# A change to a kernel

A Trainium2 kernel in Tile. Each change is traced through the code before it is run; then its result is given, and at the end why.

## The inputs

From the reference program:

~~~python
D_MODEL = 1024
BATCH = 1
SEQ = 128
DEPTH = 2
DEC_BATCH = 1
DEC_SEQ = 256
PAST_LEN = 128
GRID_W = 64
HEAD_DIM = 64
N_MOD = 9
D_FF = 2816
FFN_RES = 0.5
H_A = 8
NA_ROWS = 8
NA_COLS = 16
NA_KEY_COLS = 2 * NA_COLS
C_B = 512
CONV_W = 3
C_POOL = 512
POOL_WINDOWS = (2, 4, 8, 16)
N_POOL = 4
HQ_D = 8
HKV_D = 2
GQA_GROUP = HQ_D // HKV_D
ROPE_BASE = 10000.0
Q_BLOCK = 128
N_EVEN = (DEPTH + 1) // 2
N_ODD = DEPTH // 2
EVEN_IN = 3 * H_A * HEAD_DIM + 3 * C_B
EVEN_MIX = H_A * HEAD_DIM + C_B
ODD_IN = C_POOL + (HQ_D + 2 * HKV_D) * HEAD_DIM
ODD_MIX = C_POOL + HQ_D * HEAD_DIM
RMS_EPS = 1e-6
NEG_INF = -1e30
kernel_name = "hybrid_diffusion_prefix_trunk_step"
_drawn_inputs = setup_inputs
def setup_inputs(seed: int = 0) -> dict:
    key = jax.random.key(seed)
    ks = jax.random.split(key, 32)
    D = D_MODEL
    def nrm(k, shape, s):
        return jax.random.normal(k, shape, jnp.float32) * s
    return {
        "x_prompt": nrm(ks[0], (BATCH, SEQ, D), 1.0),
        "x_sample": nrm(ks[1], (DEC_BATCH, DEC_SEQ, D), 1.0),
        "cache_a_k": nrm(ks[2], (DEC_BATCH, N_EVEN, H_A, PAST_LEN, HEAD_DIM), 1.0),
        "cache_a_v": nrm(ks[3], (DEC_BATCH, N_EVEN, H_A, PAST_LEN, HEAD_DIM), 1.0),
        "cache_d_k": nrm(ks[4], (DEC_BATCH, N_ODD, HKV_D, PAST_LEN, HEAD_DIM), 1.0),
        "cache_d_v": nrm(ks[5], (DEC_BATCH, N_ODD, HKV_D, PAST_LEN, HEAD_DIM), 1.0),
        "c": nrm(ks[6], (DEC_BATCH, D), 1.0),
        "c_ctx": nrm(ks[7], (D,), 1.0),
        "mod_w": nrm(ks[8], (DEPTH, D, N_MOD * D), 0.5 * D ** -0.5),
        "mod_b": nrm(ks[9], (DEPTH, N_MOD * D), 0.01),
        "norm_w": 1.0 + nrm(ks[10], (DEPTH, 6, D), 0.05),
        "ffn_w1": nrm(ks[11], (DEPTH, 2, D, 2 * D_FF), D ** -0.5),
        "ffn_w2": nrm(ks[12], (DEPTH, 2, D_FF, D), D_FF ** -0.5),
        "ev_w_in": nrm(ks[13], (N_EVEN, D, EVEN_IN), D ** -0.5),
        "ev_rpb": nrm(ks[14], (N_EVEN, H_A, 2 * NA_ROWS - 1, 2 * NA_COLS - 1), 0.1),
        "ev_conv_w": nrm(ks[15], (N_EVEN, CONV_W, C_B), CONV_W ** -0.5),
        "ev_conv_b": nrm(ks[16], (N_EVEN, C_B), 0.01),
        "ev_w_out": nrm(ks[17], (N_EVEN, EVEN_MIX, D), EVEN_MIX ** -0.5),
        "od_w_in": nrm(ks[18], (N_ODD, D, ODD_IN), D ** -0.5),
        "od_pool_w": nrm(ks[19], (N_ODD, N_POOL, C_POOL // N_POOL, C_POOL // N_POOL), (C_POOL // N_POOL) ** -0.5),
        "od_pool_scale": 1.0 + nrm(ks[20], (N_ODD, C_POOL), 0.05),
        "od_q_norm": 1.0 + nrm(ks[21], (N_ODD, HEAD_DIM), 0.05),
        "od_k_norm": 1.0 + nrm(ks[22], (N_ODD, HEAD_DIM), 0.05),
        "od_w_out": nrm(ks[23], (N_ODD, ODD_MIX, D), ODD_MIX ** -0.5),
    }
def setup_inputs(seed=0):
    import zlib
    import numpy as np
    out = dict(_drawn_inputs(seed))
    spreads = {}
    factors = {'cache_a_k': 2.936,
     'cache_d_k': 5.179,
     'cache_d_v': 4.203,
     'mod_b': 2.866,
     'ev_rpb': 8.0,
     'ev_conv_b': 8.0,
     'od_pool_scale': 4.589,
     'od_q_norm': 8.0}
    for name, (base, spread) in spreads.items():
        noise = np.random.default_rng([zlib.crc32(name.encode()), seed]).standard_normal(out[name].shape)
        drawn = base * np.exp(spread * noise) if base else spread * noise
        out[name] = __import__('jax').numpy.asarray(drawn.astype(out[name].dtype))
    for name, factor in factors.items():
        out[name] = (out[name] * factor).astype(out[name].dtype)
    return out
~~~

## The kernel

This version passes the check below. Parts that the changes do not touch are left out, as marked.

~~~python
from contextlib import ExitStack, contextmanager
import numpy as np
import concourse.bacc as bacc
import concourse.bass as bass
import concourse.tile as tile
from concourse import mybir
from concourse.bass_utils import run_bass_kernel_spmd
from concourse.masks import make_identity
F32 = mybir.dt.float32
F32R = mybir.dt.float32r
BF16 = mybir.dt.bfloat16
I32 = mybir.dt.int32
# ... lines 13 to 15 left out
P = 128
D = 1024
KC = D // P
NT = 3
TOK = NT * P
NF = 22
EPS = 1e-6
RS = -0.5
GRID_W = 64
# ... lines 25 to 30 stand in the diff
        nc = self.nc
        pool = lambda name, bufs=1, **kw: ctx.enter_context(tc.tile_pool(name=name, bufs=bufs, **kw))
        self.cp = pool("const")
        self.sp = pool("small", 2)
        self.wp = pool("weights")
        self.pp = pool("psum", 1, space=bass.MemoryType.PSUM)
        self.dp = pool("scratch", 1, space=bass.MemoryType.DRAM)
        self.uid = 0
        const = lambda name, shape: self.cp.tile(shape, F32, tag=name, name=name)
        cc = const("cc", [P, KC, 2])
        nc.scalar.dma_start(cc, io["cond"])
# ... lines 42 to 48 stand in the diff
        nc.gpsimd.dma_start(self.mbT, io["mod_bT"])
        self.sel = const("sel", [P, 2])
# ... lines 51 to 66 stand in the diff
    def name(self, s):
        self.uid += 1
        return f"{s}_{self.uid}"
    def psum(self, bank):
        return self.pp.tile([P, 512], F32, tag=f"B{bank}", name=self.name(f"psB{bank}"))
    def acc_banks(self, t):
        return [self.psum(2 + 2 * t), self.psum(3 + 2 * t)]
    def start_stream(self, order):
        self.order = order
        self.index = {k: i for i, k in enumerate(order)}
        assert len(self.index) == len(order)
        self.loaded = 0
        self.raw = {}
        self.halves = {}
        self.half_list = [(i, h) for i, k in enumerate(order) if k[0] != "mod" for h in range(2)]
        n = [i for i, k in enumerate(order) if k[0] == "w1"][:3]
        self.half_list[:6] = [(i, h) for h in range(2) for i in n]
        self.half_pos = {ih: n for n, ih in enumerate(self.half_list)}
        self.half_alloc = {}
        self.prepped = 0
        self.live = set()
        self.current = None
        self.top = 0
    def unit_src(self, key):
        kind = key[0]
        if kind == "mod":
            return self.io["mod_w"][key[1], key[2]], 2048
        if kind in ("w1", "w2"):
            return self.io["ffn_" + kind][key[1], key[2]], 2048
        ap = self.io[kind][key[1]]
        return ap, ap.shape[-1]
    def load_upto(self, i):
        while self.loaded <= min(i, len(self.order) - 1) and len(self.raw) < RAW_BUFS:
            src, n = self.unit_src(self.order[self.loaded])
            raw = self.wp.tile([P, 2048], F32, tag="raw", name=self.name("raw"), bufs=RAW_BUFS)
            self.nc.sync.dma_start(raw[:, :n], src)
            self.raw[self.loaded] = (raw, n)
            self.loaded += 1
    def prep(self, count, defer=False):
        nc = self.nc
        later = []
        for _ in range(count):
            if self.prepped == len(self.half_list):
                break
            ih = self.half_list[self.prepped]
            i, h = ih
            special = ih in self.half_alloc
            self.load_upto(i)
            if i not in self.raw:
                break
            if not special:
                if len(self.live) == HALF_BUFS:
                    break
                self.live.add(ih)
            raw, n = self.raw[i]
            n2 = n // 2
            src = raw[:, h * n2 : (h + 1) * n2]
            if special:
                hi, lo = self.half_alloc.pop(ih)()
            else:
                hi = self.wp.tile([P, 1024], F32R, tag="whi", name=self.name("whi"), bufs=HALF_BUFS)
                lo = self.wp.tile([P, 1024], F32R, tag="wlo", name=self.name("wlo"), bufs=HALF_BUFS)
            hi, lo = hi[:, :n2], lo[:, :n2]
            nc.scalar.copy(hi, src)
            sub = lambda lo=lo, src=src, hi=hi: nc.vector.tensor_tensor(lo, src, hi.bitcast(F32), ALU.subtract)
            if defer:
                later.append(sub)
            else:
                sub()
            self.halves[ih] = (hi, lo)
            if h == 1:
                del self.raw[i]
            self.prepped += 1
        return later
    def spare_half(self):
# ... lines 142 to 148 left out
    def half(self, key, h, ahead=HALF_BUFS - 1, hold=False):
        i = self.use(key)
        if self.current is not None:
            self.live.discard(self.current)
        need = self.half_pos[(i, h)] + 1 - self.prepped
        self.prep(max(0, need))
        assert (i, h) in self.halves, (key, h)
        self.prep(max(0, self.half_pos[(i, h)] + 1 + ahead - self.prepped))
        self.current = None if hold else (i, h)
        return self.halves.pop((i, h))
    def release(self, key, h):
        self.live.discard((self.index[key], h))
    def mod_begin(self, r, bank):
        if r % 3 == 2:
            self.mod_aux = self.sp.tile([P, 512], F32, tag="maux", name=self.name("maux"), bufs=1)
            self.nc.gpsimd.dma_start(self.mod_aux, self.io["mod_aux"][r // 3])
    def mod_pe(self, key, bank):
        _, r, u = key
        i = self.use(key)
        self.load_upto(i)
        raw, _ = self.raw.pop(i)
        if u == 0:
            self.mod_begin(r, bank)
            self.mod_ps = self.psum(bank)
        for kk in range(2):
            k = 2 * u + kk
            for g in range(4):
                self.nc.tensor.matmul(
                    self.mod_ps[32 * g : 32 * g + 32, 0:256], self.csT[:, k, :],
                    raw[:, kk * D + 256 * g : kk * D + 256 * (g + 1)],
                    start=(k == 0), stop=(k == KC - 1),
                )
    def mod_unit(self, key, bank):
        self.mod_pe(key, bank)
        if key[2] == 3:
            self.mod_rows(key[1])
            self.mod_finish(key[1], bank)
    def mod_dve(self, key, bank):
        nc = self.nc
        _, r, u = key
        i = self.index[key]
        def piece(kk, c):
            def run():
                if kk == c == 0:
                    self.use(key)
                    self.load_upto(i)
                    if u == 0:
                        self.mod_begin(r, bank)
                        self.mod_acc = self.cp.tile([P, 2, D], F32, tag="macc", name=self.name("macc"))
                k = 2 * u + kk
                w = self.raw[i][0][:, kk * D : (kk + 1) * D]
                acc, sc = self.mod_acc[:, c, :], self.csT[:, k, c : c + 1]
                if k == 0:
                    nc.vector.tensor_scalar(acc, w, sc, None, op0=ALU.mult)
                else:
                    nc.vector.scalar_tensor_tensor(acc, w, sc, acc, op0=ALU.mult, op1=ALU.add)
                if kk == c == 1:
                    del self.raw[i]
            return run
        def reduce():
            self.mod_ps = self.psum(bank)
            for c in range(2):
                for g in range(4):
                    nc.tensor.matmul(
                        self.mod_ps[32 * g : 32 * g + 32, 0:256], self.ones[:, c, :],
                        self.mod_acc[:, c, 256 * g : 256 * (g + 1)], start=(c == 0), stop=(c == 1),
                    )
# ... lines 216 to 229 stand in the diff
    def mod_rows(self, r):
        self.mod_row = self.sp.tile([P, 256], F32, tag="mrow", name=self.name("mrow"), bufs=1)
        if r % 3 < 2:
            self.nc.vector.tensor_copy(self.mod_row, self.mod_ps[:, 0:256])
        else:
            self.nc.vector.tensor_tensor(self.mod_row, self.mod_ps[:, 0:256], self.mod_aux[:, 0:256], ALU.add)
    def mod_finish(self, r, bank):
        nc = self.nc
        s, kind = divmod(r, 3)
        rows = self.mod_row
        if kind < 2:
            tp = self.psum(bank)
            for j in range(2):
                nc.tensor.transpose(tp[:, j * P : (j + 1) * P], rows[:, j * P : (j + 1) * P], self.ident)
            res = self.mod_vec(kind)
            for j in range(2):
                src = tp[:, j * P : (j + 1) * P].rearrange("p (g c) -> p c g", c=32)[:, 0:2, :]
                dst = res.rearrange("p c (g j) -> p c g j", j=2)[:, :, :, j]
                per = lambda v: v.rearrange("p (g j) -> p g j", j=2)[:, :, j].unsqueeze(1).to_broadcast([P, 2, 4])
                nc.vector.tensor_tensor(dst, src, per(self.mbT[:, s, kind, :]), ALU.add)
                if kind == 1:
                    nc.vector.tensor_tensor(dst, dst, per(self.nwT[:, s, :]), ALU.mult)
            (self.shift if kind == 0 else self.scale)[s] = res
        else:
            half = 1.0 if s in (1, 4) else 0.5
            nc.vector.scalar_tensor_tensor(rows, rows, half, self.mod_aux[:, 256:512], op0=ALU.mult, op1=ALU.mult)
            scr = self.dp.tile([2, 4, 256], F32, tag="gscr", name=self.name("gscr"), bufs=2)
            for c in range(2):
                nc.gpsimd.dma_start(scr[c], rows.rearrange("(g c) n -> g c n", c=32)[:, c, :])
            gate = self.cp.tile([P, 2, D], F32, tag="gate", name=self.name("gate"))
            nc.gpsimd.dma_start(
                gate.rearrange("p c d -> p (c d)"),
                scr.rearrange("c g n -> (c g n)").partition_broadcast(P),
            )
            self.gates[s] = gate
# ... lines 265 to 285 left out
    def squares(self, srcs):
        ss = self.sp.tile([P, 2], F32, tag="ss2", name=self.name("ss2"), bufs=4)
        for h in range(2):
            self.square(srcs[h], ss[:, h : h + 1])
        return ss
    def square(self, src, ss):
        junk = self.cp.tile([P, 512], BF16, tag="junk", name=self.name("junk"))
        self.nc.scalar.activation(junk, src, AF.Square, scale=1.0 / 32.0, accum_out=ss)
    def post_steps(self, t, acc, s):
        square, gating, rstd, update = self.post_parts(t, acc, s)
# ... lines 296 to 298 left out
    def post_parts(self, t, acc, s):
# ... lines 300 to 304 left out
        def square(h):
            if "ss" not in st:
                st["ss"] = self.sp.tile([P, 2], F32, tag="ss2", name=self.name("ss2"), bufs=4)
            self.square(acc[h], st["ss"][:, h : h + 1])
        def gating(h):
            if "tmp" not in st:
                st["tmp"] = self.cp.tile([P, D], F32, tag="ptmp", name=self.name("ptmp"))
            nc.vector.scalar_tensor_tensor(st["tmp"][:, cols[h]], acc[h], RS, gate[:, cond, cols[h]],
                                           op0=ALU.mult, op1=ALU.mult)
        def rstd():
            st["z"] = self.rstd_of(st["ss"][:, 0:1], ss2=st["ss"][:, 1:2])
        def update():
            for h in range(2):
                xs = self.x[:, t, cols[h]]
                nc.vector.scalar_tensor_tensor(xs, st["tmp"][:, cols[h]], st["z"], xs, op0=ALU.mult, op1=ALU.add)
        return square, gating, rstd, update
    def stat_steps(self, t):
        nc = self.nc
        st = {}
        def squares():
# ... lines 325 to 332 stand in the diff
        return squares, rstd, scale
    def transpose_x(self, xn, banks):
        tp = [self.psum(b) for b in banks]
        for k in range(KC):
            self.nc.tensor.transpose(tp[k // 4][:, (k % 4) * P : (k % 4 + 1) * P], xn[:, k * P : (k + 1) * P],
                                     self.ident)
        return tp
    def evac_steps(self, t, tp, s):
# ... lines 341 to 343 left out
        def modulate():
            st["tmp"] = [self.sp.tile([P, 4, P], F32, tag=f"xtmp{q}", name=self.name("xtmp"), bufs=1)
                         for q in range(2)]
            for c in range(4):
                nc.vector.tensor_scalar(
                    st["tmp"][0][:, c, :], tp[0][:, c * P : (c + 1) * P],
                    self.scale[s][:, cond, c : c + 1], self.shift[s][:, cond, c : c + 1],
                    op0=ALU.mult, op1=ALU.add,
# ... lines 352 to 362 left out
    def split(self, hi, lo, src, defer=False):
# ... lines 364 to 366 left out
    def order_begin(self):
        self.ordered = ExitStack()
        self.ordered.enter_context(self.tc.manual_schedule())
    def order_end(self):
        self.ordered.close()
    def mm3(self, out, ah, al, bh, bl, first, last):
        nc = self.nc
        nc.tensor.matmul(out, ah, bh, start=first, stop=False)
        nc.tensor.matmul(out, ah, bl, start=False, stop=False)
        nc.tensor.matmul(out, al, bh, start=False, stop=last)
    def down(self, s, keys, nchunk, act, special, nmain, pieces):
        nc = self.nc
        acc = [self.acc_banks(t) for t in range(NT)]
        units = [k for k in keys if k[0] != "mod"]
        chunks = [(k, h) for k in units for h in range(2)]
        for c, al in special.items():
            self.half_alloc[(self.index[chunks[c][0]], chunks[c][1])] = al
        def emit(t, c, w, last):
            wh, wl = w
            ah, al = act(c)
            for h in range(2):
                self.mm3(
                    acc[t][h], ah[:, t * P : (t + 1) * P], al[:, t * P : (t + 1) * P],
                    wh[:, h * 512 : (h + 1) * 512], wl[:, h * 512 : (h + 1) * 512], c == 0, last,
                )
        pieces += [f for k in keys if k[0] == "mod" for f in self.mod_dve(k, 0)]
        for c in range(nmain):
            w = self.half(*chunks[c], ahead=4)
            for t in range(NT):
                emit(t, c, w, False)
            self.emit_pieces(pieces, -(-len(pieces) // max(1, nmain - 3 - c)))
        while pieces:
            self.emit_pieces(pieces, 2)
        tail = list(range(nmain, nchunk))
        ws = {}
        for c in tail:
            ws[c] = self.half(*chunks[c], ahead=min(4, nchunk - 1 - c), hold=True)
            emit(0, c, ws[c], c == tail[-1])
        if s == 5:
            for t in range(NT):
                for c in tail if t else ():
                    emit(t, c, ws[c], c == tail[-1])
# ... lines 409 to 415 left out
        squares, rstd, scale = self.stat_steps(0)
        squares(), rstd()
        xn = scale()
# ... lines 419 to 426 left out
        gating, rstd, update = self.post_steps(1, acc[1], s)
# ... lines 428 to 430 left out
        squares, rstd, scale = self.stat_steps(1)
# ... lines 432 to 436 left out
        xn1 = scale()
# ... lines 438 to 440 left out
        def rest(early, late, fill):
# ... lines 442 to 444 left out
            square, gate, rstd, update = self.post_parts(2, acc[2], s)
            modulate1()
            gate(1), split1(0), square(0), gate(0), split1(1), square(1)
            rstd()
            later = self.prep(1, defer=True)
# ... lines 450 to 452 left out
            squares, rstd, scale = self.stat_steps(2)
            squares(), rstd()
            xn2 = scale()
            early(0)
            finish = early(1)
            modulate2, split2 = self.evac_steps(2, self.transpose_x(xn2, (4, 5)), s + 1)
            modulate2(), split2(0), split2(1)
            if finish:
                finish()
            early(2)
            late()
        return rest
    def ffn(self, s, p1, p2, fill, rest):
        tc, nc = self.tc, self.nc
        es = ExitStack()
        units = [k for k in p1 if k[0] != "mod"]
        if s == 0:
# ... lines 470 to 476 stand in the diff
        def g_of(f):
            j = f // 3
            if j not in groups:
                if j < 7:
                    groups[j] = (big(), big())
                else:
                    groups[j] = tuple(fp.tile([P, TOK], F32R, tag=n, name=self.name(n)) for n in ("ghz", "glz"))
            c0 = (f % 3) * TOK
            return [b[:, c0 : c0 + TOK] for b in groups[j]]
        def sil_tile():
            return fp.tile([P, TOK], F32, tag="sil", name=self.name("sil"), bufs=2)
        def gate_up(f, pg, pu, cols):
# ... lines 489 to 491 left out
            nc.scalar.activation(sil[:, :n], pg[:, :n], AF.Silu)
            gt = fp.tile([P, TOK], F32, tag="gt", name=self.name("gt"), bufs=2)
            nc.vector.tensor_tensor(gt[:, :n], pu[:, :n], sil[:, :n], ALU.mult)
            self.split(gh[:, cols], gl[:, cols], gt[:, :n])
        def mm_half(ps2, w, h, cols):
            n = cols.stop - cols.start
            for gu in range(2):
                for kk in range(4):
                    k = 4 * h + kk
                    c0 = kk * 256 + gu * P
# ... lines 502 to 506 left out
        else:
# ... lines 508 to 511 left out
            ws = {}
# ... lines 513 to 522 left out
            def run_t2(n):
# ... lines 524 to 531 left out
                if h == 1:
                    gn = sil_tile()
                    nc.scalar.activation(gn[:, 0:P], pn[u][:, 0:P], AF.Silu)
                    nc.vector.tensor_tensor(gn[:, 0:P], pn[u][:, P:256], gn[:, 0:P], ALU.mult)
                    return u, gn
                return None
            def fold(u, gn):
                tp = self.psum((4, 1)[u])
                nc.tensor.transpose(tp[:, 0:P], gn[:, 0:P], self.ident)
                gh, gl = g_of(u)
                self.split(gh[:, t2], gl[:, t2], tp[:, 0:P])
# ... lines 543 to 545 left out
            def late():
                todo = []
                for n in range(3):
                    todo.append(run_t2(n))
                    self.release(units[n // 2], n % 2)
                    self.prep(1)
                fold(*todo[1])
                get(3)
                run_ab(3)()
                pending.append(run_t2(3))
                self.release(units[1], 1)
                self.prep(1)
            rest(early, late, fill)
        pieces = []
        ahead = p1[p1.index(units[done]) + 1 :]
        for key in units[done:]:
            on_pe = []
            while ahead and ahead[0][0] == "mod":
                k = ahead.pop(0)
                if k[1] in PE_ROUNDS:
                    on_pe.append(k)
                else:
                    pieces += self.mod_dve(k, 2)
            ahead = ahead[1:]
            bank = (0, 4, 6)[(NF - 1 - key[2]) % 3]
            ps2 = [self.psum(bank), self.psum(bank + 1)]
            for h in range(2):
                mm_half(ps2, self.half(key, h), h, slice(0, TOK))
                while pending:
                    fold(*pending.pop())
                if h == 1:
                    gate_up(key[2], *ps2, slice(0, TOK))
                self.emit_pieces(pieces, 2)
            for k in on_pe:
                self.mod_unit(k, 3)
        nxt = self.down(s, p2, NF, g_of, {c: lambda: (big()[:, :1024], big()[:, :1024]) for c in range(15, 20)}, 15, pieces)
        es.close()
        return nxt
    def start(self, units):
        nc, io = self.nc, self.io
        with self.tc.tile_pool(name="start", bufs=1, reuse_waits="tile") as tp:
            raw0 = {}
            def load(g):
# ... lines 589 to 622 stand in the diff
                        b = self.mbT[:, 0, v, k : k + 1]
                        if v == 0:
                            nc.vector.tensor_scalar(vec[0][:, :, k], src, b, None, op0=ALU.add)
# ... lines 626 to 631 stand in the diff
                    nc.vector.tensor_scalar(tmp[:, 0:P], xnT[:, k, 0:P], vec[1][:, 0, k : k + 1],
                                            vec[0][:, 0, k : k + 1], op0=ALU.mult, op1=ALU.add)
# ... lines 634 to 652 stand in the diff
        if p is None:
            p = mp.tile([P, n], F32, tag=f"p{n}", name=self.name("p"), bufs=3 if n > 128 else 4)
        l = self.sp.tile([P, 1], F32, tag="l", name=self.name("l"), bufs=4)
        self.nc.scalar.activation(p, src, AF.Exp, bias=neg, scale=t_scale, accum_out=l)
        return p, l
    def normalise(self, p, l):
        r = self.sp.tile([P, 1], F32, tag="r", name=self.name("r"), bufs=4)
        self.nc.vector.reciprocal(r, l)
        self.nc.vector.tensor_scalar(p, p, r, None, op0=ALU.mult)
    def neg_max(self, src, scale):
        nc = self.nc
        m = self.sp.tile([P, 1], F32, tag="m", name=self.name("m"), bufs=4)
        nc.vector.tensor_reduce(m, src, axis=AX.X, op=ALU.max, negate=True)
        if not isinstance(scale, float):
            nc.vector.tensor_scalar(m, m, scale, None, op0=ALU.mult)
        return m
    def attention_steps(self, mp, qk, kk, vstat, bias_fn, qscale, mh, ml):
# ... lines 670 to 673 left out
        for n in range(len(items) + depth):
# ... lines 675 to 677 left out
            if n < len(items):
                i, e, t = items[n]
                sp = self.psum(2 + n % 3)
                if e < 2:
# ... lines 682 to 686 left out
                    src = sp[:, :384]
                    dst = None
                    if b is not None:
                        dst = mp.tile([P, 384], F32, tag="p384", name=self.name("p"), bufs=3)
                        nc.vector.tensor_tensor(dst, src, b[:, t, :], ALU.add)
                        src = dst
                    probs[n] = [self.softmax(mp, src, 384, qs, self.neg_max(src, qs), dst)]
                else:
# ... lines 695 to 697 left out
                    for g in range(2):
                        src = sp[:, g * P : (g + 1) * P]
# ... lines 700 to 702 left out
            if m >= 0:
                i, e, t = items[m]
                tp = self.psum(5)
# ... lines 706 to 733 left out
    def mixer(self, s, p1, p2, fill, rest):
        es, ea = ExitStack(), ExitStack()
        pool = lambda e, n: e.enter_context(self.tc.tile_pool(name=f"{n}{s}", bufs=1, reuse_waits="tile"))
# ... lines 737 to 742 left out
        tp = pool(es, "tail")
# ... lines 744 to 750 left out
        for kk in range(rows):
# ... lines 752 to 756 left out
    def moving_first(self, keys, rows, width, blocks, banks, rest, fill):
        ps = [[self.psum(b) for b in banks[t]] if t < 2 else None for t in range(NT)]
        halves = [(k, h) for k in keys for h in range(2)]
        ws = []
# ... lines 761 to 777 left out
    def proj_tile(self, key, h, bank, between=None):
        wh, wl = self.half(key, h)
        ps = self.psum(bank)
# ... lines 781 to 788 left out
    def even(self, p1, fill, rest, mp, mh, ml):
# ... lines 790 to 801 left out
        units = [k for k in p1 if k[0] == "ev_v"]
# ... lines 803 to 836 left out
        evac = {"q": evac_q, "k": evac_k, "xb": evac_xb, "cg": evac_cg, "bg": evac_bg}
# ... lines 838 to 853 left out
        for key in p1:
# ... lines 855 to 858 left out
            for h in range(2):
                kind, j = EV_TILES[key[1]][h]
                step = None
                if kind in ("xb", "cg", "bg"):
                    step = lambda: next(att, None)
                    step()
                ps = self.proj_tile(key, h, n % 2, step)
                n += 1
                evac[kind](j, ps)
        for _ in att:
            pass
    def odd(self, p1, fill, rest, mp, mh, ml):
# ... lines 871 to 890 left out
        units = [k for k in p1 if k[0] == "od_qkv"]
# ... lines 892 to 898 left out
        def qk_finish(t):
            pq, pkv = acc[t]
            raw = qp.tile([P, 12, 64], F32, tag="qraw", name=self.name("qraw"), bufs=2)
# ... lines 902 to 914 left out
            for a, (h0, h1) in enumerate(((0, 8), (8, 10))):
# ... lines 916 to 924 left out
                for b in range(2):
                    nc.vector.tensor_tensor(wv[:, b], xv[:, 1 - b], sinE[:, b : b + 1, :].to_broadcast([P, n, 32]),
                                            ALU.mult)
                nc.vector.tensor_tensor(x, x, cosE.to_broadcast([P, n, 64]), ALU.mult)
                nc.vector.tensor_tensor(x, x, sq[:, h0:h1, :], ALU.add)
            if t == 0:
                nc.gpsimd.dma_start(io["state_d_k"], raw[:, 8:10, :].rearrange("p h d -> p (h d)"))
                nc.gpsimd.dma_start(io["state_d_v"], v[:, 0, :])
            return raw
        def qk_transpose(t, raw):
            tp = self.psum((0, 6, 4)[t])
            for i in range(4):
                nc.tensor.transpose(tp[:, i * P : (i + 1) * P],
                                    raw[:, 2 * i : 2 * i + 2, :].rearrange("p h d -> p (h d)"), self.ident)
            nc.scalar.copy(qT[:, :, t * P : (t + 1) * P], tp.rearrange("p (i q) -> p i q", i=4))
            tk = self.psum((1, 7, 5)[t])
            nc.tensor.transpose(tk[:, 0:P], raw[:, 8:10, :].rearrange("p h d -> p (h d)"), self.ident)
            c0 = 384 if t == 0 else (t - 1) * P
            nc.vector.tensor_copy(kz[0:64, 0, c0 : c0 + P], tk[0:64, 0:P])
            nc.vector.tensor_copy(kz[64:128, 1, c0 : c0 + P], tk[64:128, 0:P])
        nc.gpsimd.dma_start(pm, io["pool_m"])
# ... lines 946 to 953 stand in the diff
        for n, (k, h) in enumerate(uc):
            if n < NT:
                raws[n] = qk_finish(n)
            if n == 1:
                qk_transpose(0, raws[0])
            if n == 2:
                qk_transpose(1, raws[1])
            w = self.half(k, h)
            if n == 0:
                ups[2] = [self.psum(1)]
            for t in range(NT):
                self.moving(ups, k, h, w, 2, 512, t, [(0, 512)])
        qk_transpose(2, raws[2])
        for t in range(NT):
            (nc.scalar.copy if t != 1 else nc.vector.tensor_copy)(un[:, t, :], ups[t][0])
# ... lines 969 to 975 stand in the diff
            nc.tensor.matmul(ps[:, 0:P], un[:, 0, c], pm[:, g, 0:P], start=True, stop=True)
            pl = mp.tile([P, TOK], F32, tag="pl", name=self.name("pl"), bufs=2)
            nc.scalar.copy(pl, ps[:, :TOK])
            yp = self.psum(7)
            nc.tensor.matmul(yp[:, :TOK], pw[:, g, :], pl, start=True, stop=True)
            yc = mp.tile([P, TOK], F32, tag="yc", name=self.name("yc"), bufs=1)
            nc.vector.tensor_scalar(yc, yp[:, :TOK], psc[:, g : g + 1], None, op0=ALU.mult)
# ... lines 983 to 986 left out
            lambda i, e: (kz[:, e, 0:384], kz[:, e, 384:512]),
            lambda i, e, c: (v[:, (1, 2, 0, 0)[c], e * 64 : e * 64 + 64] if c != 2
                             else cv[:, e * 64 : e * 64 + 64]),
            lambda i, e: None, lambda i, e, t: qs[t][:, 2 * i + e : 2 * i + e + 1],
            lambda i: mh[:, 4 + i, :], lambda i: ml[:, 4 + i, :],
        )
# ... lines 993 to 1000 stand in the diff
    [("xb", 0), ("cg", 0)], [("bg", 0), ("xb", 1)], [("cg", 1), ("bg", 1)],
    [("xb", 2), ("cg", 2)], [("bg", 2), ("xb", 3)], [("cg", 3), ("bg", 3)],
]
EV_COL = {"q": 0, "k": 4, "bg": 12, "cg": 16, "xb": 20}
# ... lines 1005 to 1013 stand in the diff
PE_ROUNDS = {3 * p[2][0] + p[2][1] for p in MOD_PLAN if p[2]}
def spread(base, extra, first, last):
    out = list(base)
    for j, e in enumerate(extra):
        out.insert(first + (j * (last - first)) // max(1, len(extra)) + j, e)
    return out
def plan():
    phases = []
    for s in range(6):
        l, j = divmod(s, 3)
        if j != 1:
            w = 2 * l + j // 2
            b1 = [("w1", w, f) for f in range(22)]
            b2 = [("w2", w, f) for f in range(11)]
        elif l == 0:
            b1 = [("ev_v", i) for i in range(2)] + [("ev_in", i) for i in range(10)]
            b2 = [("ev_out", i) for i in range(4)]
        else:
            b1 = [("od_qkv", i) for i in range(4)] + [("od_uc", i) for i in range(2)]
            b2 = [("od_out", i) for i in range(4)]
# ... lines 1034 to 1040 stand in the diff
    order = []
    for s, (p1, p2, fill) in enumerate(phases):
        order += p1[:2] + fill + p1[2:] + p2
    return phases, order
def build(ctx, tc, io):
# ... lines 1046 to 1051 stand in the diff
            tr.half_alloc[tr.index[p1[0]], 1] = tr.spare_half
        rest = (tr.mixer if s % 3 == 1 else tr.ffn)(s, p1, p2, fill, rest)
    tr.order_end()
def host_arrays(i):
    f = lambda a: np.ascontiguousarray(np.asarray(a))
    a = {}
    a["x_prompt"] = f(i["x_prompt"][0])
    a["x_sample"] = f(i["x_sample"][0])
    cond = np.stack([np.asarray(i["c_ctx"]), np.asarray(i["c"])[0]], axis=-1)
    a["cond"] = f(cond.reshape(KC, P, 2).transpose(1, 0, 2))
    nw = np.asarray(i["norm_w"])
    a["norm_pre"] = f(nw[:, 0::2].reshape(6, KC, P).transpose(2, 0, 1))
    mw = np.asarray(i["mod_w"]).reshape(2, 4, 2, P, 9, D)
    a["mod_w"] = f(mw.transpose(0, 4, 1, 3, 2, 5)).reshape(18, 4, P, 2048)
    first = np.asarray(i["mod_w"])[0, :, 0:2048].reshape(KC, P, 2, 4, 256)
    a["mod_first"] = f(first.transpose(3, 2, 1, 0, 4))
    mb = np.asarray(i["mod_b"]).reshape(6, 3, D)
    a["mod_bT"] = f(mb[:, 0:2].reshape(6, 2, KC, P).transpose(3, 0, 1, 2))
# ... lines 1070 to 1073 left out
    sel = np.zeros((4, 32, 2), np.float32)
    sel[:, 0, 0] = sel[:, 1, 1] = 1.0
    a["sel"] = sel.reshape(P, 2)
    w1 = np.asarray(i["ffn_w1"]).reshape(4, KC, P, 2, NF, P)
# ... lines 1078 to 1081 left out
    sel = [[EV_COL[k] + j for k, j in pair] for pair in EV_TILES]
# ... lines 1083 to 1090 left out
    rows = list(range(512)) + [512 + h * 64 + d for h in heads for d in range(64)]
# ... lines 1092 to 1112 left out
        for n, c0 in ((P, 0), (256, P)):
# ... lines 1114 to 1154 left out
~~~

## The check

Each version is built for the chip and then run in the instruction-level simulator with its race detector on. The run must end, and the outputs must be finite and agree with the reference within bounds. A version can fail by a data race, a semaphore race, a deadlock, NaN or inf, wrong values, a read of memory that it has not written, or a refusal by the build. The simulator fills memory that was never written with NaN and refuses most reads of bytes that still belong to an earlier tile. Tile gives a tile its slot at its first write; tiles of one tag take their slots in the order in which the code first writes them, while other ready work may be reordered; a deadlock over slots is found when the kernel is built.

## Change 1, to the kernel above

~~~diff
--- before.py
+++ after.py
@@ -25,6 +25,7 @@
 POOL_WINDOWS = (2, 4, 8, 16)
 RAW_BUFS = 4
 HALF_BUFS = 3
+WARM = 16
 class Trunk:
     def __init__(self, ctx, tc, io):
         self.ctx, self.tc, self.nc, self.io = ctx, tc, tc.nc, io
@@ -42,7 +43,7 @@
         self.x = const("x", [P, NT, D])
         for t in range(NT):
             src = io["x_prompt"] if t == 0 else io["x_sample"][(t - 1) * P : t * P]
-            nc.scalar.dma_start(self.x[:, t, :], src)
+            nc.sync.dma_start(self.x[:, t, :], src)
         self.nwT = const("nwT", [P, 6, KC])
         nc.gpsimd.dma_start(self.nwT, io["norm_pre"])
         self.mbT = const("mbT", [P, 6, 2, KC])
@@ -51,16 +52,13 @@
         nc.gpsimd.dma_start(self.sel, io["sel"])
         self.csT = const("csT", [P, KC, 32])
         nc.vector.memset(self.csT, 0.0)
-        nc.scalar.activation(self.csT[:, :, 0:2], cc, AF.Silu)
+        self.cc = cc
         self.ident = const("ident", [P, P])
         make_identity(nc, self.ident)
         self.ones = const("ones", [P, 2, 32])
         nc.vector.memset(self.ones, 0.0)
         for c in range(2):
             nc.vector.memset(self.ones[:, c, c : c + 1], 1.0)
-        nc.vector.tensor_scalar(self.nwT, self.nwT, RS, None, op0=ALU.mult)
-        for j in range(6):
-            nc.vector.tensor_scalar(self.mbT[:, j, 1, :], self.mbT[:, j, 1, :], 1.0, None, op0=ALU.add)
         self.xh = self.cp.tile([P, KC, TOK], F32R, tag="xh", name="xh")
         self.xl = self.cp.tile([P, KC, TOK], F32R, tag="xl", name="xl")
         self.gates, self.shift, self.scale = {}, {}, {}
@@ -216,14 +214,17 @@
             self.mod_rows(r)
         def finish():
             self.mod_finish(r, bank)
-        reduce.alone = finish.alone = True
+        reduce.wait, finish.wait = True, False
         return [piece(kk, c) for kk in range(2) for c in range(2)] + ([reduce, finish] if u == 3 else [])
     def emit_pieces(self, pieces, n):
+        if pieces and getattr(pieces[0], "wait", False):
+            pieces[0].wait = False
+            return
         while n > 0 and pieces:
-            alone = hasattr(pieces[0], "alone")
+            alone = hasattr(pieces[0], "wait")
             pieces.pop(0)()
             n -= 1
-            if alone or (pieces and hasattr(pieces[0], "alone")):
+            if alone or (pieces and hasattr(pieces[0], "wait")):
                 break
     def mod_vec(self, kind):
         return self.sp.tile([P, 2, KC], F32, tag=("shift", "scale")[kind], name=self.name("mv"))
@@ -325,8 +326,8 @@
             st["ss"] = self.squares([self.x[:, t, 0:512], self.x[:, t, 512:1024]])
         def rstd():
             st["z"] = self.rstd_of(st["ss"][:, 0:1], ss2=st["ss"][:, 1:2])
-        def scale():
-            xn = self.cp.tile([P, D], F32, tag="xn", name=self.name("xn"))
+        def scale(tag="xn"):
+            xn = self.cp.tile([P, D], F32, tag=tag, name=self.name("xn"))
             nc.vector.tensor_scalar(xn[:, 0:512], self.x[:, t, 0:512], st["z"], None, op0=ALU.mult)
             nc.scalar.activation(xn[:, 512:], self.x[:, t, 512:], AF.Copy, scale=st["z"])
             return xn
@@ -470,7 +471,6 @@
             done = 3
             pending = []
             banks = self.start(units[:3])
-            self.order_begin()
         fp = es.enter_context(tc.tile_pool(name=f"ffn{s}", bufs=1, reuse_waits="tile"))
         big = lambda: fp.tile([P, 3 * TOK], F32R, tag="g", name=self.name("g"), bufs=14)
         groups = {}
@@ -589,34 +589,68 @@
                 for v in range(2):
                     raw0[g, v] = tp.tile([P, KC, 256], F32, tag=f"m0_{g}_{v}", name=f"m0_{g}_{v}")
                     nc.sync.dma_start(raw0[g, v], io["mod_first"][g, v])
-            load(0)
-            self.load_upto(2)
-            for g in range(1, 4):
-                load(g)
+            def load_half(u, h):
+                if h == 0:
+                    raw = self.wp.tile([P, 2048], F32, tag="raw", name=self.name("raw"), bufs=RAW_BUFS)
+                    self.raw[self.loaded] = (raw, 2048)
+                    self.loaded += 1
+                raw = self.raw[u][0]
+                nc.sync.dma_start(raw[:, h * D : (h + 1) * D], self.unit_src(units[u])[0][:, h * D : (h + 1) * D])
+            for step in (0, (0, 0), (1, 0), (2, 0), 1, 2, (0, 1), 3, (1, 1), (2, 1)):
+                if isinstance(step, int):
+                    load(step)
+                else:
+                    load_half(*step)
             xnT = tp.tile([P, KC, TOK], F32, tag="xnT", name="xnT")
-            for t in range(NT):
-                squares, rstd, scale = self.stat_steps(t)
-                squares(), rstd()
-                ps = self.transpose_x(scale(), (2 * t, 2 * t + 1))
+            self.order_begin()
+            first = self.sp.tile([P, 1], F32, tag="l", name=self.name("l"), bufs=4)
+            nc.scalar.activation(first, self.ones[:, 0, 0:1], AF.Sqrt)
+            stats = [self.stat_steps(t) for t in range(NT)]
+            def transposed(t, xn):
+                ps = self.transpose_x(xn, (2 * t, 2 * t + 1))
                 for q in range(2):
                     (nc.vector.tensor_copy if q == 0 else nc.scalar.copy)(
                         xnT[:, 4 * q : 4 * q + 4, t * P : (t + 1) * P], ps[q].rearrange("p (c q) -> p c q", c=4))
+            warm = self.psum(7)
+            for _ in range(WARM):
+                nc.tensor.transpose(warm[:, 0:P], self.ident, self.ident)
+            stats[0][0](), stats[0][1]()
+            stats[1][0]()
+            xn0 = stats[0][2]()
+            stats[1][1]()
+            stats[2][0]()
+            xn1 = stats[1][2]("ptmp")
+            stats[2][1]()
+            transposed(0, xn0)
+            xn2 = stats[2][2]()
+            transposed(1, xn1)
+            nc.scalar.activation(self.csT[:, :, 0:2], self.cc, AF.Silu)
+            transposed(2, xn2)
+            nc.vector.tensor_scalar(self.nwT, self.nwT, RS, None, op0=ALU.mult)
+            for j in range(6):
+                nc.vector.tensor_scalar(self.mbT[:, j, 1, :], self.mbT[:, j, 1, :], 1.0, None, op0=ALU.add)
             vec = [self.mod_vec(v) for v in range(2)]
             self.shift[0], self.scale[0] = vec
             banks = [self.psum(b) for b in range(6)]
-            for g in range(4):
-                po = self.psum(7)
+            ws, rowsof = {}, {}
+            def mods(g):
+                ps = self.psum(6)
                 for v in range(2):
-                    ps = self.psum(6)
                     for kk in range(2):
                         for q in range(4):
-                            nc.tensor.matmul(ps[32 * q : 32 * q + 32, 0:256], self.csT[:, 2 * q + kk, :],
-                                             raw0[g, v][:, 2 * q + kk, :], start=(kk == 0), stop=(kk == 1))
-                    rows = self.sp.tile([P, 256], F32, tag="mrow", name=self.name("mrow"), bufs=1)
-                    nc.vector.tensor_copy(rows, ps[:, 0:256])
-                    for j in range(2):
-                        nc.tensor.matmul(po[:, 4 * v + 2 * j : 4 * v + 2 * j + 2], rows[:, j * P : (j + 1) * P],
-                                         self.sel, start=True, stop=True)
+                            nc.tensor.matmul(ps[32 * q : 32 * q + 32, 256 * v : 256 * v + 256],
+                                             self.csT[:, 2 * q + kk, :], raw0[g, v][:, 2 * q + kk, :],
+                                             start=(kk == 0), stop=(kk == 1))
+                rows = tp.tile([P, 512], F32, tag="rows", name=self.name("rows"))
+                nc.vector.tensor_copy(rows, ps)
+                rowsof[g] = rows
+            def vectors(g):
+                rows = rowsof[g]
+                po = self.psum(7)
+                for i in range(4):
+                    nc.tensor.matmul(po[:, 2 * i : 2 * i + 2], rows[:, i * P : (i + 1) * P], self.sel,
+                                     start=True, stop=True)
+                for v in range(2):
                     for j in range(2):
                         k = 2 * g + j
                         src = po[:, 4 * v + 2 * j : 4 * v + 2 * j + 2]
@@ -626,6 +660,7 @@
                         else:
                             nc.vector.tensor_scalar(vec[1][:, :, k], src, b, self.nwT[:, 0, k : k + 1],
                                                     op0=ALU.add, op1=ALU.mult)
+            def evac(g):
                 for j in range(2):
                     k = 2 * g + j
                     tmp = self.sp.tile([P, TOK], F32, tag=f"xtmp{j}", name=self.name("xtmp"), bufs=1)
@@ -634,19 +669,51 @@
                     nc.scalar.activation(tmp[:, P:TOK], xnT[:, k, P:TOK], AF.Identity,
                                          bias=vec[0][:, 1, k : k + 1], scale=vec[1][:, 1, k : k + 1])
                     self.split(self.xh[:, k, :], self.xl[:, k, :], tmp)
-                h = g // 2
-                if g % 2 == 0:
-                    ws = [self.half(u, h, ahead=0, hold=True) for u in units]
-                for u in range(3):
-                    for gu in range(2):
-                        for j in range(2):
-                            k = 2 * g + j
-                            c0 = (k % 4) * 256 + gu * P
-                            self.mm3(banks[2 * u + gu][:, :TOK], ws[u][0][:, c0 : c0 + P], ws[u][1][:, c0 : c0 + P],
-                                     self.xh[:, k, :], self.xl[:, k, :], k == 0, k == KC - 1)
-                if g % 2 == 1:
-                    for u in units:
-                        self.release(u, h)
+            def weights(u, h):
+                ws[u, h] = self.half(units[u], h, ahead=0, hold=True)
+            def products(g, u):
+                for gu in range(2):
+                    for j in range(2):
+                        k = 2 * g + j
+                        c0 = (k % 4) * 256 + gu * P
+                        w = ws[u, g // 2]
+                        self.mm3(banks[2 * u + gu][:, :TOK], w[0][:, c0 : c0 + P], w[1][:, c0 : c0 + P],
+                                 self.xh[:, k, :], self.xl[:, k, :], k == 0, k == KC - 1)
+            def next_weights(u):
+                self.release(units[u], 0)
+                weights(u, 1)
+            mods(0)
+            self.prep(1)
+            vectors(0)
+            evac(0)
+            for u in range(3):
+                weights(u, 0)
+            products(0, 0)
+            mods(1)
+            products(0, 1)
+            vectors(1)
+            evac(1)
+            products(0, 2)
+            mods(2)
+            products(1, 0)
+            next_weights(0)
+            vectors(2)
+            evac(2)
+            products(1, 1)
+            next_weights(1)
+            products(1, 2)
+            next_weights(2)
+            products(2, 0)
+            mods(3)
+            products(2, 1)
+            vectors(3)
+            evac(3)
+            products(2, 2)
+            self.prep(1)
+            for u in range(3):
+                products(3, u)
+                self.release(units[u], 1)
+                self.prep(1)
         return banks
     def softmax(self, mp, src, n, t_scale, neg, dst=None):
         p = dst
@@ -946,8 +1013,8 @@
         nc.gpsimd.dma_start(pw, io["pool_w"])
         nc.gpsimd.dma_start(psc, io["pool_scale"])
         mods = [k for k in p1 if k[0] == "mod"]
-        while mods[0][1] in PE_ROUNDS:
-            self.mod_unit(mods.pop(0), 3)
+        for k in mods:
+            self.mod_unit(k, 3)
         ups = [[self.psum(2)], [self.psum(3)], None]
         uc = [(k, h) for k in p1 if k[0] == "od_uc" for h in range(2)]
         raws = {}
@@ -969,7 +1036,7 @@
         eq.close()
         mp = self.more_pool(eq, "soft")
         def pooling(g):
-            ps = self.psum(0)
+            ps = self.psum(g % 2)
             c = slice(g * P, (g + 1) * P)
             nc.tensor.matmul(ps[:, P:TOK], un[:, 1, c], pm[:, g, P:384], start=True, stop=False)
             nc.tensor.matmul(ps[:, P:TOK], un[:, 2, c], pm[:, g, 384:640], start=False, stop=True)
@@ -993,8 +1060,6 @@
         for n, _ in enumerate(att):
             if n % 2 == 0 and n // 2 < 4:
                 pooling(n // 2)
-            if n % 2 == 1 and mods:
-                self.mod_unit(mods.pop(0), 1)
         eq.close()
 EV_TILES = [
     [("q", 0), ("q", 1)], [("q", 2), ("q", 3)], [("k", 0), ("k", 1)], [("k", 2), ("k", 3)],
@@ -1005,9 +1070,9 @@
 MOD_PLAN = [
     ([(0, 2), (1, 0), (1, 1), (2, 0)], 12, None),
     ([(2, 1)], 4, (1, 2)),
-    ([(3, 0), (3, 1)], 8, (2, 2)),
-    ([(4, 0), (4, 1)], 8, (3, 2)),
-    ([(5, 0), (5, 1)], 8, (4, 2)),
+    ([(3, 0), (3, 1), (4, 0)], 12, (2, 2)),
+    ([(4, 1), (5, 0), (5, 1)], 12, (3, 2)),
+    ([], 0, (4, 2)),
     ([], 0, (5, 2)),
 ]
 FILL = 3
@@ -1034,7 +1099,7 @@
         rounds, n1, fill = MOD_PLAN[s]
         ext = [("mod", 3 * a + b, u) for a, b in rounds for u in range(4)]
         fill = [("mod", 3 * fill[0] + fill[1], u) for u in range(4)] if fill else []
-        b1 = spread(b1, ext[:n1], (4, 6, 6, 6, 6, 6)[s], len(b1))
+        b1 = spread(b1, ext[:n1], (5, 6, 6, 6, 6, 6)[s], len(b1))
         for n, k in enumerate(fill[FILL:]):
             b1.insert(((0, 3, 0, 0, 3, 0)[s] or 3) + 2 * n, k)
         phases.append((b1, spread(b2, ext[n1:], 0, 6), fill[:FILL]))
@@ -1046,6 +1111,7 @@
     tr = Trunk(ctx, tc, io)
     phases, order = plan()
     tr.start_stream(order)
+    tr.half_alloc[tr.index["w1", 0, 3], 0] = tr.spare_half
     rest = None
     for s, (p1, p2, fill) in enumerate(phases):
         if s:
~~~

### Trace

1. The diff, hunk by hunk.
   - A constant WARM=16 is added, and the x loads move to the sync queue.
   - The `csT` Silu, the `nwT` scale and the `mbT` +1 move from `__init__` into `start`.
   - `emit_pieces` gains a `wait` flag on `reduce`; `finish` carries the flag as False.
   - `scale` takes a tag ("xn" or "ptmp").
   - `order_begin` moves into `start`.
   - `start` is rewritten: half loads, warm-up transposes into bank 7, both v in bank 6 (columns 0-255 and 256-511), a tag "rows" of 2 KiB, interleaved products in banks 0-5.
   - `odd` runs all its mods on bank 3 at once, and pooling alternates banks 0 and 1.
   - MOD_PLAN phases 2 and 3 now hold 12 mods in p1, up from 8; phase 4 holds none.
   - Phase 0 spreads its mods from 5 instead of 4.
   - `build` gives half ("w1",0,3),0 to `spare_half`.

2. Moved preparation. Is `csT` read before the Silu? `nc.scalar.activation(self.csT[:, :, 0:2], self.cc, AF.Silu)` stands before `mods(0)`, and the `nwT` and `mbT` operations stand before `vectors(0)`. Every first read follows its writer in the code, and Tile adds the semaphores.

3. Statistics. xn0 takes tag xn and xn1 takes ptmp (both [P, D] F32). xn2 takes xn only after `transposed(0, xn0)` has been emitted, so the single slot frees without a cycle. z0 is read by scale 0 before rstd 1 runs.

4. Bank 6 in `mods`. Each quadrant q gets v=0 start, v=0 add, v=1 start, v=1 add. The Trainium skill's PSUM page states that a starting matmul clears bits over the bank and quadrant, not data. v=0 is already finished and its columns keep their data. All 128 partitions × 512 columns are written before the copy to `rows`.

5. Weight halves in `start`. `prep(1)` gives (0,0); `weights(1,0)` and `weights(2,0)` bring live to 3. Each `next_weights` releases one half and prepares one. After `products(2, 2)` prepped is 6, so `prep(1)` takes (3,0), which is special and is not counted in live. Then each release/prep pair gives (3,1), (4,0), (4,1), with live at 3 at most. No assertion fails. The body of `spare_half` is left out.

6. Space. The start pool grows from 65,536 + 12,288 = 77,824 to 79,872 bytes. Printed const tags come to about 64,928, weights to 57,344 and small to about 7.9 KB, so near 210.1 KB against about 212,800. The rstd and `spare_half` tags are not printed, so the total cannot be closed exactly; the printed part fits.

7. `emit_pieces`. A `reduce` now costs one skipped call, then one call for itself, and `finish` costs another. Pieces built in `ffn` carry bank 2 (`self.mod_dve(k, 2)`), while `down` accumulates in banks 2 to 7 (`self.psum(2 + 2 * t)`). Are all bank-2 pieces emitted before `down`? Each unit gives two calls with n=2.

8. Phase 0. first=5, last=22, 12 mods: mod j is met at key 4+17j//12 = 4,5,6,8,9,11,12,13,15,16,18,19. Key 8 leaves R,F; key 9 skips, then R; key 10 F, then two pieces. The second round's F goes at key 15. The third round: key 19 emits its four pieces, key 20 skips then R, key 21 emits F in its first call. Nothing is left, so phase 0 closes with one call to spare.

9. Phase 2. first=6, last=22, rounds 9, 10, 12, none of them in PE_ROUNDS {5,8,11,14,17}. Mod j is met at key 5+16j//12 = 5,6,7,9,10,11,13,14,15,17,18,19. The extra fill mod at index 3 belongs to round 8 and goes to the PE list. The two calls of each key:
   - keys 5, 6, 7: emptied.
   - key 9: p0p1, p2p3; left R F.
   - key 10 (+a): skip, R; left F a0-3.
   - key 11 (+b): F, a0a1.
   - key 12: a2a3, b0b1.
   - key 13 (+c): b2b3, c0c1.
   - key 14 (+d R F): c2c3, d0d1.
   - key 15 (+e): d2d3, skip.
   - key 16: R, F; left e0-3.
   - key 17 (+f): e0e1, e2e3.
   - key 18 (+g): f0f1, f2f3.
   - key 19 (+h R F): g0g1, g2g3; left h0-3 R F.
   - key 20: h0h1, h2h3.
   - key 21: skip, R. Left: F.

10. F reaches `down` inside `pieces`. p2 adds no mod there, since ext[12:] is empty. At c=0 the three `emit(t, c, w, False)` calls first write the acc tiles, so acc[0][0] holds B2. Then `emit_pieces(pieces, 1)` runs F: `mod_finish(12, 2)`, s=4, kind 0, hence `tp = self.psum(bank)` with bank 2 and transposes into it. Tag B2 is one buffer in a pool of bufs 1. Its holder acc[0][0] is still accumulated by chunks 1 to 21 and read afterwards.

11. Does any order let the transpose through? PE work runs under `self.tc.manual_schedule()`, whose name and use say the code order is kept. The transpose stands on TensorE ahead of chunk 1's matmuls, and its slot frees only after those matmuls. That is a cycle. How the builder treats `manual_schedule` is not printed beyond the name.

12. Was this present before? With 8 mods in phase 2 and no skipped call, there was far more room, so the fault comes with this change. Phase 3 has the same list length and the same first=6, so its round 16 also leaves F with bank 2.

13. Remaining places. `raw` never holds more than 4, the cap `len(self.raw) < RAW_BUFS` in `load_upto`. In `odd`, the mods are now only the PE round 14 and bank 3 is free until `ups`. Shift and scale have 2 buffers: shift[4] takes the slot of shift[2], which is read early in phase 2. These close.

14. Weighing. The leftover F is a count fixed in Python, independent of timing, and leads to a slot cycle on B2 in phase 2's down projection. A cycle over slots is found when the kernel is built, so it is met before any value. The forecast is a deadlock. What could spare it is a builder that lets the transpose slip behind the accumulation.

Verdict before the run: it deadlocks (chance of passing: 8 in 100).

### Result

The version deadlocked.

~~~text
DeadlockException: Deadlock detected!
Tile raw_1084_6271 (needed by I-6272, InstDMACopy from kernel.py::100) is waiting for a slot of tag 'raw' of pool 'weights' (bufs=4); all of that tag's slots are held by raw_1046_6020, raw_1055_6090, raw_1072_6173, raw_1079_6225.
Tile psB2_1075_6197 (needed by I-6198, InstMatmult from kernel.py::244) is waiting for a slot of tag 'B2' of pool 'psum' (bufs=1); all of that tag's slots are held by psB2_1066_6167.
Tile whi_1080_6227 (needed by I-6229, InstTensorCopy from kernel.py::128) is waiting for a slot of tag 'whi' of pool 'weights' (bufs=3); all of that tag's slots are held by whi_1058_6120, whi_1073_6175, whi_1077_6203.
If the tiles on a line above must be live at the same time, raise bufs= for their tag or give some of them another tag.
  line 1211, in kernel: with tile.TileContext(nc) as tc, ExitStack() as ctx:
~~~

## Trying a fix

Step 10 found this fault. `psB2_1075_6197`, wanted by the `InstMatmult` at line 244, is the transpose target of `mod_finish(12, 2)`; its holder `psB2_1066_6167` is `acc[0][0]`. The `raw` and `whi` waits follow. Step 12's phase 3 leftover needs the same repair.

~~~diff
--- before.py
+++ after.py
@@ -579,4 +579,6 @@
             for k in on_pe:
                 self.mod_unit(k, 3)
+        while pieces:
+            self.emit_pieces(pieces, 2)
         nxt = self.down(s, p2, NF, g_of, {c: lambda: (big()[:, :1024], big()[:, :1024]) for c in range(15, 20)}, 15, pieces)
         es.close()
~~~

The loop empties every bank-2 list before `down` writes `acc[0][0]`, so `finish` takes and frees B2 first, in phases 2 and 3 alike. It ends even on a waiting `reduce`, whose flag is cleared by the skipped call. No tile or byte is added, and pieces made inside `down` keep bank 0. The remaining risk is a fault in later phases or in values that the build error hid, some of it in left-out lines; it weighs little. Chance of passing: 84 in 100.

The patched version passed the check.

The run confirms that emptying the bank-2 queue before `down` removes the slot cycle and leaves values that agree; it was not run on a chip. The patch cures the fault for the check and keeps all 12 mods in phases 2 and 3. It gives up placing the leftover `finish` behind the first chunk's products. Phase 3 was not tested alone, and no other printed place needs mending.

## Why change 1 failed

The deciding rule is that a one-buffer bank tag stays with its tile until that tile's last use. Where the first write of a new tile of the tag stands ahead of such a use in the kept order of one engine, neither can run. It comes from the check's slot rules, the code and the message. Before the change, 8 mods and no skipped call emptied the queue at key 20.

On a chip. The build stops while the instructions are being ordered, so no program exists and nothing reaches a chip.

The trace in hindsight. The decisive steps are 9 to 11: the hand run of keys 5 to 21 leaves exactly one `finish`, and step 10 places it at c=0 after `acc[0][0]` holds B2. The result settles step 11's doubt about whether the scheduled order could let the transpose through.

Recounted and agreeing: the key positions of phases 0 and 2, one spare call in phase 0, the start pool's 79,872 bytes, and the half counts. Step 12's "far more room" is two calls: without the change, key 20 takes the last `reduce` and `finish`, and key 21 has nothing to do.

Phase 3's leftover (step 12) was never shown by a message; the patched version empties that queue by the same loop. `done` outside phase 0, `spare_half` and part of the space sum are on left-out lines. The passing run shows that they close in the patched version.

To carry over. When a change adds deferred pieces or makes one consume an extra emission call, run the queue by hand to the last key and check that no piece that takes a new tile of a bank is emitted while that bank's only slot holds a running accumulation.
